# A change to a kernel

A Trainium2 kernel in Tile. Each change is traced through the code before it is run; then its result is given, and at the end why.

## The inputs

From the reference program:

~~~python
D_MODEL = 2048
BATCH = 1
SEQ = 256
DEPTH = 1
DEC_BATCH = 8
DEC_SEQ = 1
PAST_LEN = 2048
PAGE_SIZE = 128
D_MIX = D_MODEL
D_GROUP = D_MIX // 4
RWKV_D = D_GROUP
RWKV_HD = 64
RWKV_H = RWKV_D // RWKV_HD
RWKV_R_DECAY = 96
RWKV_R_A = 96
RWKV_R_GATE = 256
RWKV_PROJ = 3 * RWKV_D + RWKV_R_DECAY + RWKV_R_A + RWKV_R_GATE
RWKV_SPLITS = (RWKV_D, 2 * RWKV_D, 3 * RWKV_D, 3 * RWKV_D + RWKV_R_DECAY, 3 * RWKV_D + RWKV_R_DECAY + RWKV_R_A)
RWKV_LN_EPS = 64e-5
S5_D = D_GROUP
S5_CH = 16
S5_G = S5_D // S5_CH
S5_N = 64
GDN_D = D_GROUP
GDN_HD = 128
GDN_H = GDN_D // GDN_HD
GDN_CONV = 4
GDN_CHUNK = 64
GDN_PROJ = 4 * GDN_D + 2 * GDN_H
LRU_D = D_MIX - RWKV_D - S5_D - GDN_D
LRU_BLOCKS = 8
LRU_BS = LRU_D // LRU_BLOCKS
LRU_CONV = 4
LRU_C = 8.0
LRU_PROJ = 2 * LRU_D
IN_SPLITS = (RWKV_PROJ, RWKV_PROJ + S5_D, RWKV_PROJ + S5_D + GDN_PROJ)
N_IN = RWKV_PROJ + S5_D + GDN_PROJ + LRU_PROJ
D_FF = 5632
FFN_CONV = 3
NORM_EPS = 1e-6
F32 = jnp.float32
~~~

The reference program's inputs, by name, type and shape:

~~~text
x_prompt: float32 [1, 256, 2048]
x_sample: float32 [8, 1, 2048]
c_prompt: float32 [1, 2048]
c_sample: float32 [8, 2048]
state_rwkv_wkv: float32 [1, 8, 8, 64, 64]
state_rwkv_shift: float32 [1, 8, 1984]
state_s5_re: float32 [1, 8, 32, 64]
state_s5_im: float32 [1, 8, 32, 64]
state_gdn: float32 [1, 8, 4, 128, 128]
state_gdn_conv: float32 [1, 8, 3, 1536]
state_lru_h: float32 [1, 8, 512]
state_lru_conv: float32 [1, 8, 3, 512]
state_ffn_conv: float32 [1, 8, 2, 11264]
ada_w: float32 [1, 2048, 12288]
ada_b: float32 [1, 12288]
norm1_g: float32 [1, 2048]
norm2_g: float32 [1, 2048]
final_g: float32 [2048]
w_in: float32 [1, 2048, 5576]
w_out: float32 [1, 2048, 2048]
rwkv_mu: float32 [1, 1984]
rwkv_w0: float32 [1, 512]
rwkv_w_up: float32 [1, 96, 512]
rwkv_a0: float32 [1, 512]
rwkv_a_up: float32 [1, 96, 512]
rwkv_g_up: float32 [1, 256, 512]
rwkv_k_k: float32 [1, 512]
rwkv_k_a: float32 [1, 512]
rwkv_r_k: float32 [1, 8, 64]
rwkv_ln_w: float32 [1, 512]
rwkv_ln_b: float32 [1, 512]
s5_lambda_re: float32 [1, 32, 64]
s5_lambda_im: float32 [1, 32, 64]
s5_log_dt: float32 [1, 32]
s5_b_re: float32 [1, 32, 64, 16]
s5_b_im: float32 [1, 32, 64, 16]
s5_c_re: float32 [1, 32, 16, 64]
s5_c_im: float32 [1, 32, 16, 64]
s5_d: float32 [1, 512]
s5_glu_w: float32 [1, 512, 512]
s5_glu_b: float32 [1, 512]
gdn_conv_w: float32 [1, 4, 1536]
gdn_a_log: float32 [1, 4]
gdn_dt_bias: float32 [1, 4]
gdn_norm_w: float32 [1, 128]
lru_conv_w: float32 [1, 4, 512]
lru_conv_b: float32 [1, 512]
lru_wr: float32 [1, 8, 64, 64]
lru_br: float32 [1, 512]
lru_wi: float32 [1, 8, 64, 64]
lru_bi: float32 [1, 512]
lru_lambda: float32 [1, 512]
ffn_w_up: float32 [1, 2048, 11264]
ffn_conv_w: float32 [1, 3, 11264]
ffn_conv_b: float32 [1, 11264]
ffn_w_down: float32 [1, 5632, 2048]
~~~

## The kernel

This version passes the check below. Parts that the changes do not touch are left out, as marked.

~~~python
import math
from functools import partial
from itertools import chain
from contextlib import ExitStack, contextmanager
import numpy as np
import concourse.bass as bass
import concourse.tile as tile
from concourse import mybir
F32 = mybir.dt.float32
F32R = mybir.dt.float32r
I32 = mybir.dt.int32
AF = mybir.ActivationFunctionType
OP = mybir.AluOpType
PSUM = bass.MemoryType.PSUM
D = 2048
LP = 256
NB = 8
NT = LP + NB
P = 128
KT = D // P
DFF = 5632
FT = DFF // P
UNIT = 8
SLOT = 4 * NT
CH = 128
RC = 64
LOG2E = 1.4426950408889634
MAGIC = 12582912.0
TWO_PI = 2.0 * math.pi
EXP_H = math.exp(-0.5)
def _fm(v):
# ... lines 32 to 47 stand in the diff
    c2 = np.float32(np.round(float(c2) * 2.0 ** 21) / 2.0 ** 21)
    c3 = np.float32(TWO_PI - float(c1) - float(c2))
    return float(c1), float(c2), float(c3)
def _constants():
    s = np.arange(P)[:, None]
    t = np.arange(P)[None, :]
    one = np.float32
    parts = {
        "ident": (s == t).astype(one),
        "blk": (s // 64 == t // 64).astype(one),
        "incl": (s <= t).astype(one),
        "strict": (s < t).astype(one),
    }
    for r in (128, 64):
        parts[f"lvl{r}"] = ((s % r // 32 == t[:, :r // 2] // 16) & (s // 16 % 2 == 1)).astype(one)
    parts["tri64"] = np.concatenate([s % 64 < t[:, :64], s % 64 <= t[:, :64]], 1).astype(one)
    parts["low"] = -np.concatenate([s % 32 // 8 == 2, s % 32 // 8 == 1], 1).astype(one)
    parts["eq8"] = (s % 8 == np.arange(8)[None, :]).astype(one)
    parts["iota"] = np.broadcast_to(np.arange(64, dtype=one)[None, :], (P, 64))
    vals = [1e-6, 1e-12, 64e-5, math.pi / 2, math.log(128.0 ** -0.5)]
    parts["val"] = np.broadcast_to(np.array(vals, dtype=one)[None, :], (P, len(vals)))
    return parts
def _where(parts):
    at, n = {}, 0
    for k, v in parts.items():
        at[k] = (n, v.shape[1])
        n += v.shape[1]
    return at, n
_IN_BLOCKS = 44
def _in_columns():
    cols = []
    base_s5 = 1984
    base_gdn = base_s5 + 512
    base_lru = base_gdn + 2056
    for i in range(4):
        cols.append(list(range(base_s5 + i * P, base_s5 + (i + 1) * P)))
    for i in range(8):
        cols.append(list(range(base_lru + i * P, base_lru + (i + 1) * P)))
    cols.append(list(range(1536, 1632)) + [-1] * 32)
    cols.append(list(range(1632, 1728)) + list(range(base_gdn + 2048, base_gdn + 2056)) + [-1] * 24)
    for i in range(2):
        cols.append(list(range(1728 + i * P, 1728 + (i + 1) * P)))
    for first in (512, 0, 1024):
        for i in range(4):
            cols.append(list(range(first + i * P, first + (i + 1) * P)))
    for first in (512, 0, 1024, 1536):
        for i in range(4):
            cols.append(list(range(base_gdn + first + i * P, base_gdn + first + (i + 1) * P)))
# ... lines 96 to 134 left out
def _ada_cols(m):
    t = m.reshape(m.shape[:-1] + (6, KT, P))
    first = []
    for j in range(8):
        first += [t[..., 0, 2 * j, :], t[..., 0, 2 * j + 1, :], t[..., 1, 2 * j, :], t[..., 1, 2 * j + 1, :]]
    rest = [t[..., s, k, :] for s in (2, 3, 4, 5) for k in range(KT)]
    return np.concatenate(first + rest, -1)
# ... lines 142 to 154 left out
def _layout(inputs):
# ... lines 156 to 161 left out
    a["x"] = np.ascontiguousarray(x.T.reshape(KT, P, NT).transpose(1, 0, 2))
    c = np.concatenate([i["c_prompt"], i["c_sample"]], 0)
    a["c"] = np.ascontiguousarray(c.T.reshape(KT, P, 9).transpose(1, 0, 2))
    aw = _ada_cols(i["ada_w"][0]).reshape(D, 96, 4, 32)
    early = aw[:, :32].reshape(8, 2, P, 8, 4, 4, 32).transpose(3, 0, 2, 1, 5, 4, 6)
    late = aw[:, 32:].reshape(KT, P, 4, 16, 2, 2, 32).transpose(2, 0, 4, 1, 5, 3, 6)
    a["ada"] = np.concatenate([early.reshape(64, P, 1024), late.reshape(128, P, 1024)], 0)
    w = np.concatenate([_pick(i["w_in"][0], col) for col in _in_columns()], 1)
    w = w.reshape(KT, P, _IN_BLOCKS, P)
    first = np.stack([w[k, :, n] for k, n in _wave()], 0)
    rest = w[:, :, WAVE:].transpose(2, 0, 1, 3).reshape(-1, P, P)
    a["win"] = _stream(np.concatenate([first, rest], 0))
    wo = i["w_out"][0].reshape(4, 4, P, KT, P)[[1, 3, 0, 2]].reshape(16, P, KT, P)
# ... lines 175 to 177 left out
    up = _ff_cols(i["ffn_w_up"][0]).reshape(KT, P, 2 * FT, P)
    a["wup"] = _stream(up.transpose(2, 0, 1, 3).reshape(-1, P, P))
    dn = i["ffn_w_down"][0].reshape(FT, P, KT, P)
# ... lines 181 to 189 left out
    for k, name in enumerate(("lru_wr", "lru_wi")):
# ... lines 191 to 211 left out
_OUT_SHAPES = {
    "o_y": (P, KT, NT),
    "o_rw": (P, 4, 64), "o_rws": (P, 4, NB, 64),
    "o_rsh": (P, 16, 9),
    "o_s5": (P, 2, 16, 9),
    "o_gd": (P, 4, P), "o_gds": (P, 4, NB, P),
    "o_gc": (P, 12, 3), "o_gcs": (P, 12, 3, NB),
    "o_lh": (P, 4, 9),
    "o_lc": (P, 4, 3), "o_lcs": (P, 4, 3, NB),
    "o_fc": (P, 88, 10), "o_fcs": (P, 88, NB),
}
def _unlayout(o):
    y = o["o_y"].transpose(2, 1, 0).reshape(NT, D)
    yp, ys = y[None, :LP], y[LP:, None]
    rw = o["o_rw"].reshape(2, 64, 4, 64).transpose(2, 0, 1, 3).reshape(1, 1, 8, 64, 64)
    rws = o["o_rws"].reshape(2, 64, 4, NB, 64).transpose(3, 2, 0, 1, 4).reshape(1, NB, 8, 64, 64)
    rsh = np.zeros((9, 1984), np.float32)
    for n, cols in enumerate(_rwkv_cols()):
        idx = np.array(cols)
        ok = idx >= 0
        rsh[:, idx[ok]] = o["o_rsh"][ok, n, :].T
    s5 = o["o_s5"].transpose(1, 3, 2, 0).reshape(2, 9, 32, 64)
    gd = o["o_gd"].transpose(1, 0, 2)[None, None]
    gds = o["o_gds"].transpose(2, 1, 0, 3)[None]
    def ungdn(v):
        return np.concatenate([v[..., 512:1024], v[..., 0:512], v[..., 1024:]], -1)
    gcp = ungdn(o["o_gc"].transpose(2, 1, 0).reshape(3, 1536))[None, None]
    gcs = ungdn(o["o_gcs"].transpose(3, 2, 1, 0).reshape(NB, 3, 1536))[None]
    lh = o["o_lh"].transpose(2, 1, 0).reshape(9, 512)
    lc = o["o_lc"].transpose(2, 1, 0).reshape(1, 1, 3, 512)
    lcs = o["o_lcs"].transpose(3, 2, 1, 0).reshape(1, NB, 3, 512)
    def unff(v):
        t = v.reshape(v.shape[:-1] + (FT, 2, P))
        return np.moveaxis(t, -2, -3).reshape(v.shape)
    fc = unff(o["o_fc"].transpose(2, 1, 0).reshape(10, 2 * DFF))
    fcp = fc[None, None, :2]
    fcs = np.stack([unff(o["o_fcs"].transpose(2, 1, 0).reshape(NB, 2 * DFF)), fc[2:]], 1)[None]
    c = np.ascontiguousarray
    return tuple(c(v) for v in (
        yp, ys,
        rw, rsh[None, :1], s5[0][None, :1], s5[1][None, :1], gd, gcp, lh[None, :1], lc, fcp,
        rws, rsh[None, 1:], s5[0][None, 1:], s5[1][None, 1:], gds, gcs, lh[None, 1:], lcs, fcs))
_HEADS = (slice(0, 64), slice(64, 128))
# ... lines 255 to 263 stand in the diff
FILL_O = (8, 4)
WEAVE = 2
ADA_AT = 8
POOL_PAIRS = (3, 6)
class _Kernel:
    def __init__(self, ctx, tc, a):
        self.ctx, self.tc, self.a = ctx, tc, a
        nc = self.nc = tc.nc
        self.V, self.S, self.T, self.G = nc.vector, nc.scalar, nc.tensor, nc.gpsimd
        self.const = ctx.enter_context(tc.tile_pool(name="const", bufs=1))
        self.acc = ctx.enter_context(tc.tile_pool(name="acc", bufs=4, space=PSUM))
        self.adaps = ctx.enter_context(tc.tile_pool(name="adaps", bufs=1, space=PSUM))
        self.mxps = ctx.enter_context(tc.tile_pool(name="mxps", bufs=3, space=PSUM))
        self.wp = ctx.enter_context(tc.tile_pool(name="wp", bufs=WP))
        self.hp = ctx.enter_context(tc.tile_pool(name="hl", bufs=HL))
        self.small = ctx.enter_context(tc.tile_pool(name="small", bufs=2))
        self.filler = iter(())
    def constants(self):
        nc, a = self.nc, self.a
        parts = _constants()
        at, n = _where(parts)
        cst = self.const.tile([P, n], F32, name="cst")
        self.c = {k: cst[:, o:o + w] for k, (o, w) in at.items()}
        at, n = _PRM
        prm = self.const.tile([P, n], F32, name="prm")
        nc.sync.dma_start(prm, a["prm"])
        nc.sync.dma_start(cst, a["cst"])
        self.p = {k: prm[:, o:o + w] for k, (o, w) in at.items()}
        self.eps = {k: self.c["val"][:, j:j + 1] for j, k in enumerate(("n", "l2", "ln", "hpi", "qs"))}
        ones = self.const.tile([P, P], F32, name="ones")
        self.V.memset(ones, 1.0)
        self.ones = ones
    def A(self, name, *dims, pool=None):
        n = int(np.prod(dims))
        pool = pool or self.ap
        t = pool.tile([P, SLOT], F32, name=name, tag=pool.name)
        return _shape(t[:, :n], dims)
    def B(self, *dims):
        t = self.trp.tile([P, 16 * P], F32, name="big")
        return _shape(t[:, :int(np.prod(dims))], dims)
    def mx(self, name, *dims):
        t = self.mxps.tile([P, 512], F32, name=name, tag="mx")
        n = int(np.prod(dims))
        return _shape(t[:, :n], dims)
    def sm(self, name, *dims):
        n = int(np.prod(dims))
        w, tag, bufs = [c for c in _SMALL if n <= c[0]][0]
        t = self.keep.tile([P, w], F32, name=name, tag=tag, bufs=bufs)
        return _shape(t[:, :n], dims)
    def packed(self, name, *shapes):
        sizes = [int(np.prod(d)) for d in shapes]
        t = self.sm(name, sum(sizes))
        at = np.cumsum([0] + sizes)
        return [_shape(t[:, at[j]:at[j + 1]], d) for j, d in enumerate(shapes)]
    def blk(self, name, n):
        return self.hf.tile([P, 2 * NT + 2], F32, name=name, tag="hf")[:, :n]
    def mul(self, o, x, y):
        self.V.tensor_tensor(o, x, y, op=OP.mult)
    def add(self, o, x, y):
        self.V.tensor_tensor(o, x, y, op=OP.add)
# ... lines 324 to 332 left out
    def act(self, o, x, f, bias=0.0, scale=1.0):
        return self.S.activation(o, x, f, bias=bias, scale=scale)
# ... lines 335 to 384 left out
    def s5_tables(self):
# ... lines 386 to 388 left out
        def t(name, n):
            used[0] += n
            return scratch[:, used[0] - n:used[0]]
        dense = []
        for j, name in enumerate(("state", "z")):
            dense.append(_shape(self.zp.tile([P, 512], F32, name=name), (2, 16, 16)))
# ... lines 395 to 401 left out
        r, k, s, c = t("r", 32), t("k", 32), t("s", 16), t("c", 16)
        th2 = t("th2", 32)
        self.V.tensor_copy(th2[:, :16], th)
        self.ts(th2[:, 16:], th, 4.0)
        self.reduce_2pi(r, th2, k)
        yield
        self.sincos(s, c, r[:, :16], k[:, :16])
        pw = self.s5pw = self.sm("s5pw", 5, 2, 16)
        t1, t2, t3 = t("t1", 16), t("t2", 16), t("t3", 16)
        self.V.memset(pw[:, 0, 0, :], 1.0)
        self.V.memset(pw[:, 0, 1, :], 0.0)
        self.mul(pw[:, 1, 0, :], mg[:, :16], c)
        self.mul(pw[:, 1, 1, :], mg[:, :16], s)
        for d, (u, v) in ((2, (1, 1)), (3, (2, 1)), (4, (2, 2))):
            self.cmul(pw[:, d, 0, :], pw[:, d, 1, :], pw[:, u, 0, :], pw[:, u, 1, :],
                      pw[:, v, 0, :], pw[:, v, 1, :], t1, t2)
        fre, fim, den = t("fre", 16), t("fim", 16), t("den", 16)
        lr, li = p["s5lr"], p["s5li"]
        self.mul(t1, lr, lr)
        self.mul(t2, li, li)
        self.add(t1, t1, t2)
        self.V.reciprocal(den, t1)
        self.ts(t3, pw[:, 1, 0, :], 1.0, op0=OP.subtract)
        self.mul(t1, t3, lr)
        self.mul(t2, pw[:, 1, 1, :], li)
        self.add(t1, t1, t2)
        self.mul(fre, t1, den)
        self.mul(t1, pw[:, 1, 1, :], lr)
        self.mul(t2, t3, li)
        self.sub(t1, t1, t2)
        self.mul(fim, t1, den)
        naim = _shape(t("naim", 80), (5, 16))
        self.ts(naim, pw[:, :, 1, :], -1.0)
        yield
        half = [(slice(64 * e, 64 * e + 64), slice(16 * e, 16 * e + 16)) for e in range(2)]
        work = self.A("s5w", 1024)
        x = [_shape(work[:, 256 * j:256 * j + 256], (16, 16)) for j in range(2)]
        res = [_shape(work[:, 512 + 256 * j:768 + 256 * j], (16, 16)) for j in range(2)]
        bb = dense[0]
        pads = [self.A(n, 2, 16, 32) for n in ("bbp", "cp")]
        for v in pads:
# ... lines 443 to 452 stand in the diff
        def inputs():
            self.cmul(res[0], res[1], dense[0][:, 0], dense[0][:, 1], b16(fre), b16(fim), *x)
            for ri in range(2):
                self.V.tensor_copy(bb[:, ri], res[ri])
            self.ts(dense[1][:, 1], dense[1][:, 1], -1.0)
            for v, o in ((bb, bbp), (dense[1], cp)):
                for h, c in half:
                    self.copy(o[h, :, :, c], v[h])
            for h in range(2):
                for ri in range(2):
                    self.copy(ab[h][ri][:, :, 3, :], bbp[:, ri, 8 * h:8 * h + 8])
        def powered(tau):
            self.cmul(res[0], res[1], bb[:, 0], bb[:, 1], b16(pw[:, 3 - tau, 0]), b16(pw[:, 3 - tau, 1]), *x)
            for ri in range(2):
                for g, qs in enumerate(both):
                    for h, c in half:
                        self.copy(ab[g][ri][h, :, tau, c], res[ri][h, qs])
        def turned(h, ri, g):
            ps = self.mx("wbps", 4, P)
# ... lines 472 to 488 stand in the diff
            for h, c in half:
                self.copy(self.s5ca[0][h, :, d - 1, c], res[0][h])
                for g, qs in enumerate(both):
                    self.copy(ca[g][h, :, d - 1, c], res[1][h, qs])
        open_ps = {}
# ... lines 494 to 499 stand in the diff
                mm = [(bbp[:, ri, q16], cp[:, ri, q16]) for ri in range(2)]
                mm.append((self.c["ident"][:, 0:32], diag[:, q16]))
                for n, (l, m) in enumerate(mm):
                    self.T.matmul(o[:, 32 * tau:32 * tau + 32], l, m, start=n == 0, stop=n == 2,
                                  tile_position=(0, 32 * tau))
                if tau < 3:
                    for ri in range(2):
                        self.T.matmul(o[:, 32 * tau + 32:], bbp[:, ri, q16],
                                      self.s5ca[ri][:, q16][:, 0:3 - tau].rearrange("p t c -> p (t c)"),
                                      start=ri == 0, stop=ri == 1, tile_position=(0, 32 * tau))
            if j == 3:
                for tau in range(4):
                    rows = slice(32 * tau, 32 * tau + 32)
                    self.copy(tz[h][rows, 4 * g:4 * g + 4, 32 * tau:], ps[rows, :, 32 * tau:])
# ... lines 514 to 521 stand in the diff
                self.ts(rh, r[:, 16:], q, op0=OP.add)
                self.ts(rh, rh, q, op0=OP.subtract)
                self.sub(rl, r[:, 16:], rh)
                self.mul(rot["rho"], iota, r[:, 16:, None].to_broadcast([P, 16, 64]))
                self.mul(rot["cos"], iota, rh[:, :, None].to_broadcast([P, 16, 64]))
            elif step == 1:
                self.reduce_2pi(rot["cos"], rot["cos"], rot["rho"], near=rot["rho"])
            elif step == 2:
                self.mul(rot["rho"], iota, rot["rl"][:, :, None].to_broadcast([P, 16, 64]))
                self.add(rot["cos"], rot["cos"], rot["rho"])
            elif step == 3:
                self.sincos(rot["sin"], rot["cos"], rot["cos"], rot["rho"])
            else:
                self.V.tensor_copy(rot["rho"], mg[:, 16:, None].to_broadcast([P, 16, 64]))
                self.V.memset(rot["rho"][:, :, 0:1], 0.0)
                self.s5cos, self.s5sin, self.s5rho = rot["cos"], rot["sin"], rot["rho"]
        iota = self.c["iota"][:, None, :].to_broadcast([P, 16, 64])
        steps = [inputs] + [partial(powered, tau) for tau in range(3)] + [partial(outputs, d) for d in range(1, 5)]
        steps += [partial(rotation, n) for n in range(5)]
        turns = [partial(turned, h, ri, g) for h in range(2) for ri in range(2) for g in range(2)]
        turns += [partial(toeplitz, h, g, j) for h in range(2) for g in range(2) for j in range(4)]
        yield steps, turns
    def s5(self):
        nc, p = self.nc, self.p
        U = self.A("s5u", 4, NT, pool=self.xp)
        for n in range(4):
            self.copy(U[:, n], self.proj(n))
        Up = U[:, :, :LP].rearrange("p n (j t) -> p n j t", t=4)
        h0, fin, sb = self.sm("s5h0", 2, 16, NB), self.sm("s5fin", 2, 16, 9), self.sm("s5sb", 2, 16, NB)
        nc.gpsimd.dma_start(h0, self.a["s5h0"])
        t1, t2 = self.sm("s5t1", 8, NB), self.sm("s5t2", 8, NB)
        flat = lambda v: v.rearrange("p a b -> p (a b)")
        Z = self.A("s5z", 4, NT, pool=self.xp)
        Zp = Z[:, :, :LP].rearrange("p n (j t) -> p n j t", t=4)
        for h in range(2):
            qs = slice(8 * h, 8 * h + 8)
            U4 = self.A("u4", 8, 80)
            self.V.memset(U4[:, :, 0:8], 0.0)
            self.V.memset(U4[:, :, 72:80], 0.0)
            for i in range(4):
                src = slice(32 * i, 32 * i + 32)
# ... lines 563 to 570 left out
            for g in range(2):
                gs, ga = slice(4 * g, 4 * g + 4), slice(8 * h + 4 * g, 8 * h + 4 * g + 4)
                ps = [self.mx("s5bp", 4, 72) for _ in range(2)]
# ... lines 574 to 602 left out
            for i in range(4):
                ps = self.mx("s5yp", 2, 72)
                for n in range(2):
                    q8 = 4 * n + i
                    q16 = 8 * h + q8
                    mm = [(self.s5ca[ri][:, q16].rearrange("p t c -> p (t c)"), HS[ri][:, q8, 0:72]) for ri in range(2)]
                    mm.append((self.s5tz[h][:, q8], U4[:, q8, 0:72]))
                    for j, (l, r) in enumerate(mm):
# ... lines 611 to 628 left out
    def lru(self):
# ... lines 630 to 657 left out
        for k, (o, b) in enumerate(((r, "lbr"), (ig, "lbi"))):
# ... lines 659 to 684 left out
    def conv(self, o, ps, w, b=None):
# ... lines 686 to 710 left out
    def shifted_steps(self, n, o):
        ps = yield from self.proj_steps(n)
        j = n - 12
        both = self.blk("raw", 2 * NT + 1)
# ... lines 715 to 722 left out
    def rsqrt(self, o, ps, bias, ebias=0.0, scale=1.0):
        self.act(o, ps, AF.Ln, bias=bias, scale=scale)
        self.act(o, o, AF.Exp, scale=-0.5, bias=ebias)
    def rwkv_in(self):
# ... lines 727 to 735 left out
        for j in range(4):
            raw = self.shifted(12 + j, xl[:, j])
            if j == 1:
                self.ab = self.sm("gab", NT)
                self.V.tensor_copy(self.ab[96:104], raw[96:104, 1:])
# ... lines 741 to 755 left out
        for n in range(4):
            for c in range(4):
                t = slice(RC * c, RC * c + RC)
                self.V.tensor_tensor_scan(cum[:, n, t], self.ones[:, :RC], sg[:, n, t], 0.0, op0=OP.mult, op1=OP.add)
# ... lines 760 to 772 left out
        sq = self.A("rsq", 4, NT)
        for n in range(4):
            self.shifted(16 + n, k[:, n])
            self.ts(kk[:, n], k[:, n], p["kk"][:, n:n + 1])
            self.act(sq[:, n], kk[:, n], AF.Square)
        for n in range(4):
            ps = self.mx("kkps", NT)
            self.T.matmul(ps, self.c["blk"], sq[:, n], start=True, stop=True)
            self.act(sq[:, n], ps, AF.Ln, bias=self.eps["l2"])
        self.act(sq, sq, AF.Exp, scale=-0.5)
        self.mul(kk, kk, sq)
        self.ts(oka, p["ka"], -1.0, 1.0, op0=OP.mult, op1=OP.add)
        for n in range(4):
            self.ts(sq[:, n], aa[:, n], p["ka"][:, n:n + 1], oka[:, n:n + 1], op0=OP.mult, op1=OP.add)
        self.mul(k, k, sq)
# ... lines 788 to 798 left out
    def rwkv_rv(self, d):
# ... lines 800 to 824 left out
        for n in range(4):
            yield from self.shifted_steps(24 + n, v[:, n])
            ps = self.mx("bonps", NT)
            self.T.matmul(ps, self.c["blk"], bon[:, n], start=True, stop=True)
# ... lines 829 to 847 left out
    def tri_inverse(self, LT, X, XT, M, nm):
# ... lines 849 to 853 left out
        D, Y = (_shape(dy[:, 256 * j:256 * j + 256], (16, 16)) for j in range(2))
        pr = _shape(self.zp.tile([P, 384], F32, name="mat", bufs=3)[:, :256], (16, 16))
# ... lines 856 to 879 left out
        G = M // 2
# ... lines 881 to 884 left out
        for u in range(0, M, G):
            z = _shape(self.zp.tile([P, 8 * P], F32, name="tz", bufs=2)[:, :G * R], (G, R))
# ... lines 887 to 905 left out
        for w in (32, 64)[:R // 64]:
            at = [(slice(b, b + w), slice(b + w, b + 2 * w)) for b in range(0, P, 2 * w)]
            zs = []
            for u in range(0, M, G):
                z = _shape(self.zp.tile([P, 8 * P], F32, name="tz", bufs=2)[:, :G * w], (G, w))
# ... lines 911 to 937 left out
    def rwkv_tri(self, d):
        AR, Bt = d["AR"], d["Bt"]
        LT, X, XT = (self.B(16, RC) for j in range(3))
# ... lines 941 to 950 left out
    def rwkv_core(self, d):
        nc = self.nc
        AR, Kt, Bt, tok, end, fin, XT, Y = (d[x] for x in ("AR", "Kt", "Bt", "tok", "end", "fin", "XT", "Y"))
        S1 = _shape(self.zp.tile([P, 512], F32, name="state", bufs=1)[:, :256], (4, RC))
# ... lines 955 to 959 left out
        for c in range(4):
            for g in range(2):
# ... lines 962 to 969 left out
                m = _shape(self.zp.tile([P, 384], F32, name="mat", bufs=3), (2, 3, RC))
# ... lines 971 to 977 left out
                rhs = _shape(self.zp.tile([P, P], F32, name="rhs", bufs=3), (2, RC))
# ... lines 979 to 983 left out
                un = _shape(self.zp.tile([P, P], F32, name="un", bufs=3), (2, RC))
# ... lines 985 to 1004 left out
    def rows(self, *xs):
        t = _shape(self.zp.tile([P, P], F32, name="rowin", tag="rhs", bufs=3), (4, 4, 8))
        if len(xs) < 4:
            self.V.memset(t, 0.0)
        for j, x in enumerate(xs):
            self.V.tensor_copy(t[:, :, j], x)
        ps = self.mx("rowps", P)
# ... lines 1012 to 1017 left out
    def rows_split(self, x, j):
        ps = self.rows(x, x, x)
        hi, o = (self.zp.tile([P, P], F32R, name="rowk", tag="un", bufs=3) for _ in range(2))
# ... lines 1021 to 1023 left out
    def rows_apart(self, rows, dtype=F32):
        o = _shape(self.ap.tile([P, SLOT], dtype, name="rowv", tag="A")[:, :NB * P], (NB, P))
# ... lines 1026 to 1028 left out
    def vectors(self):
        t = _shape(self.zp.tile([P, 8 * P], F32, name="tz", bufs=2), (4, NB, 32))
# ... lines 1031 to 1034 left out
        ps = self.mx(name, w)
# ... lines 1036 to 1043 left out
    def rwkv_samples(self, d, Y):
# ... lines 1045 to 1047 left out
        for e, h in enumerate(half):
            self.V.tensor_copy(own(2 * e)[h], s["kk"][h])
            self.mul(own(2 * e + 1)[h], s["r"][h], s["w"][h])
        st = [self.A("rst", 2, NB, 64) for _ in range(2)]
# ... lines 1052 to 1057 left out
        ps = self.mx("rsts", 4, 2, NB)
        ident = self.c["ident"].rearrange("p (n e c) -> p n e c", n=4, e=2)
        for e, h in enumerate(half):
# ... lines 1061 to 1067 left out
        self.T.matmul(pd, self.c["blk"], dots, start=True, stop=True)
# ... lines 1069 to 1091 left out
    def rwkv_out(self, d, Y):
        p = self.p
        t = self.A("rot", 4, NT)
        for n in range(4):
            ps = self.mx("lnps", NT)
            self.T.matmul(ps, self.c["blk"], Y[:, n], start=True, stop=True)
            self.stt(Y[:, n], ps, -1.0 / 64.0, Y[:, n])
            self.act(t[:, n], Y[:, n], AF.Square)
            yield
        for n in range(4):
            ps = self.mx("lnps2", NT)
            self.T.matmul(ps, self.c["blk"], t[:, n], start=True, stop=True)
# ... lines 1104 to 1112 left out
    def gdn_state(self):
# ... lines 1114 to 1121 left out
        ps = self.mx("gtps", 3, 8)
        for j, (o, w) in enumerate(((0, P), (P, P), (2 * P, NB))):
            self.T.transpose(ps[:w, j], self.ab[96:104, o:o + w], self.c["ident"][96:104, 96:104])
            self.copy(gt[:w, j], ps[:w, j])
        y, sp, be, t1, t2, t3, ea, g = self.packed("gsm", *[(3, 4)] * 8)
# ... lines 1127 to 1133 left out
        ps = self.mx("gcps", 2, 4)
        self.T.matmul(ps, self.c["incl"], g[:, 0:2], start=True, stop=True)
        self.copy(gc, ps)
        ps = self.mx("gtot", 2, 4)
        self.T.matmul(ps, self.ones, g[:, 0:2], start=True, stop=True)
# ... lines 1139 to 1142 left out
        for j, v in enumerate((g, be)):
            self.mul(own[0:NB, j], v[0:NB, 2, :, None].to_broadcast([NB, 4, NB]), eye)
        ps = self.mx("gsps", 2, 4, NB)
        self.T.matmul(ps, self.ones[0:NB], own[0:NB], start=True, stop=True)
# ... lines 1147 to 1150 left out
    def gdn_blocks(self, d):
        cv0, pre, cw = (d[k] for k in ("cv0", "pre", "cw"))
        raw = self.sm("graw", 12, 11)
        for j, nm in enumerate("kqv"):
# ... lines 1155 to 1168 left out
    def gdn_norm(self, x, b):
        sq = self.A("gsq", 4, NT)
        self.act(sq, x, AF.Square)
        for n in range(4):
            ps = self.mx("gnps", NT)
            self.T.matmul(ps, self.ones, sq[:, n], start=True, stop=True)
            self.act(sq[:, n], ps, AF.Ln, bias=self.eps["n"])
        self.act(sq, sq, AF.Exp, scale=-0.5, bias=b)
        self.mul(x, x, sq)
    def gdn_k(self, d):
        nc = self.nc
        g, gc, be, k = (d[x] for x in ("g", "gc", "be", "k"))
# ... lines 1181 to 1194 left out
        both = self.B(2, 8, P)
        LT, X, XT = both[:, 0], both[:, 1], self.B(8, P)
        strict4 = self.c["strict"][:, None, :].to_broadcast([P, 4, P])
        for c in range(2):
# ... lines 1199 to 1206 left out
            bm = _shape(self.zp.tile([P, 512], F32, name="z"), (4, P))
# ... lines 1208 to 1212 left out
        kc, EG, DT, be, tail, gend, nbe, k, q, v = (
            d[x] for x in ("kc", "EG", "DT", "be", "tail", "gend", "nbe", "k", "q", "v"))
# ... lines 1215 to 1243 left out
    def gdn_core(self, d):
# ... lines 1245 to 1247 left out
        S = _shape(self.zp.tile([P, 512], F32, name="state", bufs=1), (4, P))
        for c in range(2):
# ... lines 1250 to 1261 left out
            vn = _shape(vn, (4, P))
# ... lines 1263 to 1280 left out
    def gdn_samples(self, d, Y):
# ... lines 1282 to 1291 left out
        ps = self.mx("gmts", 4, 4, NB)
# ... lines 1293 to 1302 left out
        self.T.matmul(pd, self.ones, kq, start=True, stop=True)
# ... lines 1304 to 1306 left out
        K1, D1 = (self.rows_split(x, j) for j, x in enumerate((s["k"], dl)))
# ... lines 1308 to 1318 left out
    def gdn_out(self, d, Y):
        t = self.A("got", 4, NT)
        self.act(t, Y, AF.Square)
        self.fill(FILL_O[0])
        for n in range(4):
            ps = self.mx("gonp", NT)
            self.T.matmul(ps, self.ones, t[:, n], start=True, stop=True)
# ... lines 1326 to 1331 left out
    def stream(self, name):
        unit = None
        for i in range(self.a[name].shape[0]):
            w = self.wp.tile([P, UNIT * P], F32, name="w")
            self.nc.sync.dma_start(w, self.a[name][i])
            for u in range(0, UNIT, PART):
                hi = self.hp.tile([P, PART * P], F32R, name="whi")
                lo = self.hp.tile([P, PART * P], F32R, name="wlo")
                v = w[:, u * P:(u + PART) * P]
# ... lines 1341 to 1343 left out
                for j in range(PART):
# ... lines 1345 to 1350 left out
        self.T.matmul(ps, w[0], x[0], start=start, stop=False)
        self.T.matmul(ps, w[0], x[1], start=False, stop=False)
        self.T.matmul(ps, w[1], x[0], start=False, stop=stop)
    def hl(self):
        h = self.hh.tile([P, KT * NT], F32R, name="xhi")
        l = self.hh.tile([P, KT * NT], F32R, name="xlo")
        return _shape(h, (KT, NT)), _shape(l, (KT, NT))
    def proj(self, n):
        if n < WAVE:
            return self.first[n]
        return self.drain(self.proj_steps(n))
    def proj_steps(self, n):
        ps = self.acc.tile([P, 512], F32, name=f"acc_p{n}", tag="acc")[:, :NT]
        for k in range(KT):
            self.mm3(ps, next(self.win), (self.h[0][:, k], self.h[1][:, k]), k == 0, k == KT - 1)
            yield
        for _ in range(self.ada_after.get(n, 0)):
            self.ada(1)
# ... lines 1369 to 1371 left out
    def drain(gen):
        while True:
            try:
                next(gen)
# ... lines 1376 to 1378 left out
    def weave(a, b, n):
        done = object()
        while True:
            some = False
            for g in [a] * n + [b]:
                if next(g, done) is not done:
# ... lines 1385 to 1388 left out
    def fill(self, n):
        for _ in range(n):
            next(self.filler, None)
    def ada_steps(self):
        for j in range(8):
            ps = self.adaps.tile([P, 512], F32, name="adaps")[:, :P]
            for u in range(0, 8, 2):
                ws = [self.ada_unit(8 * j + u + v) for v in range(2)]
                for k in (2 * u + 2, 2 * u + 3, 2 * u, 2 * u + 1):
                    for g in range(4):
                        at = 512 * (k % 2) + 128 * g
                        self.last_ada = self.T.matmul(ps[32 * g:32 * g + 32], self.cs[:, k],
                                                      ws[k // 2 - u][:, at:at + P], start=k == 2,
                                                      stop=k == KT - 3, tile_position=(0, 32 * g))
# ... lines 1403 to 1406 left out
        for j in range(4):
            ps = self.adaps.tile([P, 512], F32, name="adaps")
            for u in range(32):
                w = self.ada_unit(64 + 32 * j + u)
                k = u // 2
                for v in range(2):
                    g = 32 * (u % 2 * 2 + v)
                    self.T.matmul(ps[g:g + 32], self.cs[:, k], w[:, 512 * v:512 * v + 512],
                                  start=k == 0, stop=k == KT - 1, tile_position=(0, g))
                if u % 4 == 3 and u < 31:
                    yield
            self.ada_end(ps, self.blk("part", 512), slice(32 + 16 * j, 48 + 16 * j))
            yield
    def ada_unit(self, n):
        w = self.wp.tile([P, UNIT * P], F32, name="w")
        self.nc.sync.dma_start(w, self.a["ada"][n])
        return w
    def ada_end(self, ps, part, at):
        n = at.stop - at.start
        self.V.transpose(part, ps)
        bias = self.p["adab"][:, at, None].to_broadcast([P, n, 9])
        self.add(self.mod[:, at], _shape(part, (n, 32))[:, :, 0:9], bias)
    def ada(self, n):
        for _ in range(int(n)):
            next(self.ada_gen, None)
    def norm_stat(self, ps):
        r = self.const.tile([P, NT], F32, name="rstd")
        self.act(r, ps, AF.Ln, bias=self.eps["n"], scale=1.0 / D)
        self.act(r, r, AF.Exp, scale=-0.5)
        return r
    def modulated(self, j, rstd, am, sh):
        x = self.x[j // 2][:, 2 * (j % 2):2 * (j % 2) + 2]
        at = slice(2 * j, 2 * j + 2)
        hi, lo = self.h[0][:, at], self.h[1][:, at]
        hf = _shape(self.blk("hf", 2 * NT), (2, NT))
        self.mul(hf, x, rstd[:, None, :].to_broadcast([P, 2, NT]))
        self.mul(hf[:, :, LP:], hf[:, :, LP:], am[:, :, 1:])
        self.add(hf[:, :, LP:], hf[:, :, LP:], sh[:, :, 1:])
        for u in range(2):
            self.act(hf[:, u, :LP], hf[:, u, :LP], AF.Identity, bias=sh[:, u, 0:1], scale=am[:, u, 0:1])
        self.copy(hi, hf)
        self.sub(lo, hf, hi.bitcast(F32))
    def modulated_early(self, j, am, sh):
        x = self.x[j // 2][:, 2 * (j % 2):2 * (j % 2) + 2]
        at = slice(2 * j, 2 * j + 2)
        hi, lo = self.h[0][:, at], self.h[1][:, at]
        hf = _shape(self.blk("hf", 2 * NT), (2, NT))
        self.mul(hf[:, :, LP:], x[:, :, LP:], am[:, :, 1:])
        self.add(hf[:, :, LP:], hf[:, :, LP:], sh[:, :, 1:])
        self.V.tensor_copy(hi[:, :, LP:], hf[:, :, LP:])
        for o in (hi, hf):
            for u in range(2):
                self.act(o[:, u, :LP], x[:, u, :LP], AF.Identity, bias=sh[:, u, 0:1], scale=am[:, u, 0:1])
        for u in range(2):
            last = self.V.tensor_tensor(lo[:, u], hf[:, u], hi[:, u].bitcast(F32), op=OP.subtract)
        return last
    def scales(self, am, sc, g):
        self.stt(am, sc, 1.0, g[:, :, None].to_broadcast([P, g.shape[1], 9]), op0=OP.add, op1=OP.mult)
# ... lines 1465 to 1475 stand in the diff
        traced = self.nc.cur_bb.bb.instructions
        n = len(traced)
        yield
        prev = {}
        for i in list(traced)[n:]:
            if i.engine in (e.engine for e in (self.T, self.V, self.S)):
                if i.engine in prev:
                    self.tc.add_manual_dep(i, prev[i.engine].name, mybir.DependencyInfo(
                        mybir.DependencyClass.NoSync, mybir.DependencyReason.DATA), reason="in_order")
                prev[i.engine] = i
    def start(self):
        nc = self.nc
        cT = _shape(self.zp.tile([P, 512], F32, name="z")[:, :KT * 9], (KT, 9))
        nc.sync.dma_start(cT, self.a["c"])
        self.constants()
        cs = self.const.tile([P, KT * 32], F32, name="cs")
        self.V.memset(cs, 0.0)
        self.cs = _shape(cs, (KT, 32))
        self.act(self.cs[:, :, 0:9], cT, AF.Silu)
        mod = self.const.tile([P, 96 * 9], F32, name="mod")
        self.mod = _shape(mod, (96, 9))
        self.ada_gen = self.ada_steps()
        self.x = [self.A("x", 4, NT, pool=self.xp) for i in range(4)]
        for i in range(4):
            nc.gpsimd.dma_start(self.x[i], self.a["x"][:, 4 * i:4 * i + 4])
        self.win = self.stream("win")
        with self.in_order():
            self.wave()
        late = self.A("late", WAVE - 4, NT, pool=self.xp)
        for n in range(4, WAVE):
            self.copy(late[:, n - 4], self.first[n])
            self.first[n] = late[:, n - 4]
# ... lines 1508 to 1519 stand in the diff
        def products(n):
            nonlocal at
            for _ in range(n):
                if len(ready) <= PART and at + len(ready) < len(order):
                    ready.extend(next(self.win) for _ in range(PART))
# ... lines 1525 to 1558 stand in the diff
    def mixers(self):
        with self.tc.issue_after(self.modulation.ins):
            ys = [self.s5(), self.lru()]
        r = self.rwkv_in()
        g = self.gdn_state()
        rv, gb = self.rwkv_rv(r), self.gdn_blocks(g)
        self.filler = chain(rv, gb)
        self.rwkv_tri(r)
        self.drain(rv)
        Y = self.rwkv_core(r)
        ys.append(Y)
        while "k" not in g:
            next(gb)
        tail = self.weave(gb, chain(self.rwkv_samples(r, Y), self.rwkv_out(r, Y)), WEAVE)
        self.filler = chain(tail, self.out_first(ys))
        self.gdn_k(g)
        self.drain(tail)
        self.gdn_qv(g)
        Y = self.gdn_core(g)
        self.gdn_samples(g, Y)
        self.gdn_out(g, Y)
        self.split(self.y[0][:, 12:], self.y[1][:, 12:], Y)
        self.drain(self.filler)
    def out_first(self, ys):
        nc = self.nc
        self.y = self.hl()
        self.wo = self.stream("wout")
        self.x = [self.A("x", 4, NT, pool=self.xp) for i in range(4)]
        for i in range(3):
            at = slice(4 * i, 4 * i + 4)
            self.split(self.y[0][:, at], self.y[1][:, at], ys[i])
            yield
        for n in range(KT):
            x, x0 = self.x[n // 4][:, n % 4], self.blk("x0", NT)
            nc.gpsimd.dma_start(x0, self.a["x"][:, n])
            ps = yield from self.out_steps(range(12))
            self.gated(x, x0, ps, self.mod[:, 32 + n])
            self.ada(n % 4 == 3)
            yield
    def out_steps(self, ks):
        ps = self.acc.tile([P, 512], F32, name="acc", tag="acc")[:, :NT]
        for k in ks:
            self.mm3(ps, next(self.wo), (self.y[0][:, k], self.y[1][:, k]), k == ks[0], k == ks[-1])
            yield
        return ps
    def out_last(self):
        for n in range(KT):
# ... lines 1606 to 1624 left out
    def square_in(self, x, n):
        sq = self.blk("sqx", NT)
        self.act(sq, x, AF.Square)
        if n == 0:
            self.ss = self.ssp.tile([P, NT], F32, name="ss")
            self.G.tensor_copy(self.ss, sq)
        elif n < KT - 1:
            self.G.tensor_tensor(self.ss, self.ss, sq, op=OP.add)
        self.last_sq = sq
    def total(self):
        ps = self.mx("ssq", NT)
        self.T.matmul(ps, self.ones, self.ss, start=True, stop=False)
        self.T.matmul(ps, self.ones, self.last_sq, start=False, stop=True)
        return ps
    def ffn_state(self):
        nc = self.nc
        cw = self.p["fcw"].rearrange("p (k n) -> p k n", n=88)
        for k, t in enumerate(self.fpre):
            self.G.tensor_tensor(t, t, cw[:, k, :, None].to_broadcast([P, 88, NB]), op=OP.mult)
        self.G.tensor_tensor(self.fpre[0], self.fpre[0], self.fpre[1], op=OP.add)
    def ffn_tiles(self):
        self.act_parts = [self.ffp.tile([P, FT * NT], F32R, name=n) for n in ("ahi", "alo")]
        self.xa = [_shape(t[:, (FT - 17) * NT:(FT - 17) * NT + KT * (NT + 10)], (KT, NT + 10)) for t in self.act_parts]
        self.am2 = _shape(self.ffp.tile([P, KT * 9], F32, name="am2"), (KT, 9))
        self.scales(self.am2, self.mod[:, 64:80], self.p["n2"])
        sh = _shape(self.ffp.tile([P, KT * 10], F32, name="sh2"), (KT, 10))
# ... lines 1651 to 1654 left out
        self.G.tensor_tensor(lo, sh, hi.bitcast(F32), op=OP.subtract)
    def ffn(self):
        nc = self.nc
        self.h = self.hl()
        rstd = self.norm_stat(self.total())
        up = self.stream("wup")
        ahi, alo = (_shape(t, (FT, NT)) for t in self.act_parts)
        raw = _shape(self.ffp.tile([P, 880], F32, name="fraw"), (88, 10))
        cw = self.p["fcw"].rearrange("p (k n) -> p k n", n=88)
        def block(pair, w):
            ps = self.acc.tile([P, 512], F32, name="acc", tag="acc")[:, :w]
            for k in range(KT):
                self.mm3(ps, next(up), (pair[0][:, k], pair[1][:, k]), k == 0, k == KT - 1)
            return ps
        first = [block(self.xa, NT + 10) for m in range(FIRST)]
# ... lines 1670 to 1672 left out
        for f in range(FT):
            gv = _shape(self.blk("gv", 2 * NT), (2, NT))
            for u in range(2):
                m = 2 * f + u
                if m < FIRST:
                    sh = self.small.tile([P, 9], F32, name="sh")
                    self.copy(sh, first[m][:, NT:NT + 9])
                    ps = self.blk("up", NT)
                    self.mul(ps, first[m][:, :NT], rstd)
# ... lines 1682 to 1691 left out
            self.ada(f % 6 == 5)
# ... lines 1693 to 1697 left out
        for n in range(KT):
            x = self.x[n // 4][:, n % 4]
            ps = self.acc.tile([P, 512], F32, name="acc", tag="acc")[:, :NT]
            for k in range(FT):
                self.mm3(ps, next(dn), (ahi[:, k], alo[:, k]), k == 0, k == FT - 1)
# ... lines 1703 to 1717 left out
    def run(self):
# ... lines 1719 to 1724 left out
        self.ada_after = {n: 1 for n in range(WAVE, 44) if n % 2 or n % 12 == ADA_AT}
# ... lines 1726 to 1738 left out
        self.fpre = [_shape(fpre.tile([P, 88 * NB], F32, name=f"fpre{k}"), (88, NB)) for k in range(2)]
# ... lines 1740 to 1747 left out
class _Halves:
    def __init__(self, tiles):
        self.tiles = tiles
    def __getitem__(self, at):
        return self.tiles[at[1] // 8][:, at[1] % 8]
def _shape(t, dims):
    if len(dims) <= 1:
        return t
    names = "abcd"[:len(dims)]
    pat = "p (" + " ".join(names) + ") -> p " + " ".join(names)
    return t.rearrange(pat, **{names[j]: dims[j] for j in range(len(dims) - 1)})
# ... lines 1759 to 1763 left out
    at, n = {}, 0
    for k, w in _PRM_WIDTHS:
        at[k] = (n, w)
# ... lines 1767 to 1784 left out
~~~

## The check

Each version is built for the chip and then run in the instruction-level simulator with its race detector on. The run must end, and the outputs must be finite and agree with the reference within bounds. A version can fail by a data race, a semaphore race, a deadlock, NaN or inf, wrong values, a read of memory that it has not written, or a refusal by the build. The simulator fills memory that was never written with NaN and refuses most reads of bytes that still belong to an earlier tile. Tile gives a tile its slot at its first write; tiles of one tag take their slots in the order in which the code first writes them, while other ready work may be reordered; a deadlock over slots is found when the kernel is built. The race detector takes semaphore waits and drains, with what follows from them, as order. Queue order serves between TensorE's matmuls and transposes, except in the row-tile case below; on another engine it does not order a compute instruction's write after an earlier compute instruction's read, whatever the distance. It also counts as data races, when nothing orders them, two engines on one PSUM bank and 32-partition quadrant, reads included; two matmuls from different row tiles of one tiling mode into one bank and quadrant; and two Pool instructions in which different Q7 cores both read or both write the same 16 partitions, the cores being counted from each operand's start partition. A wait on an engine's compute instruction covers its earlier compute instructions. Most reads of SBUF or PSUM bytes last written under another tensor's name are refused, padding included.

## Change 1, to the kernel above

~~~diff
--- before.py
+++ after.py
@@ -32,16 +32,7 @@
     v = np.asarray(v)
     return v.reshape(-1, P).T
 def _wave():
-    late = [(k, n) for k in range(KT - 2) for n in range(4, WAVE)]
-    order = [(k, n) for k in range(KT - 2) for n in range(4)]
-    at, step = len(late) - 4 - 16, order[48:]
-    order[48:] = late[:at]
-    for j, x in enumerate(step):
-        order += [x, late[at + j]]
-    order += late[at + 8:]
-    for k in (KT - 2, KT - 1):
-        order += [(k, n) for n in range(WAVE)]
-    return order
+    return [(k, n) for k in range(KT) for n in range(WAVE)]
 def _two_pi_parts():
     c1 = np.float32(6.28125)
     c2 = np.float32(np.float64(TWO_PI) - np.float64(c1))
@@ -255,9 +246,9 @@
 _SMALL = ((32, "ks", 16), (96, "km", 7), (288, "kl", 6))
 PART, WP, HL, NA = 4, 6, 3, 12
 WAVE, FIRST = 6, 4
-STEPS = (0, 1, 2, 3, 5, 7, 9, 11, 24, 25, 25, 26, 26)
-TURNS = tuple(range(6, 14)) + (13, 14, 15, 15, 16, 17, 17, 18, 19, 19, 20, 21, 21, 22, 23, 23)
-LAG, EACH, LAST = 4, 2, 7
+STEPS = (0, 2, 4, 6, 8, 10, 12, 14, 24, 25, 25, 26, 26)
+TURNS = (12, 13, 13, 14, 14, 15, 15, 16, 17, 17, 18, 18, 19, 20, 20, 21, 22, 22, 23, 23, 24, 25, 25, 26)
+LAG, EACH = 6, 3
 FILL_TRI = {"r": (10, 9, 6, 6, 6), "g": (8, 6, 6, 6, 6)}
 FILL_R = (1, 4, 5)
 FILL_G = (8, 6)
@@ -443,10 +434,14 @@
             self.G.memset(v, 0.0)
         bbp, cp = pads
         ab = [[self.A(f"ab{ri}", 8, 4, 32) for ri in range(2)] for h in range(2)]
-        for v in chain(*ab):
+        diag = self.A("s5dd", 16, 32)
+        ca = [self.A(f"ca{h}", 8, 4, 32) for h in range(2)]
+        tz = [self.A("tz0", 8, P), ab[1][1].rearrange("p a b c -> p a (b c)")]
+        for v in (*chain(*ab), work, diag, *ca, tz[0]):
             self.G.memset(v, 0.0)
+        self.s5tz = tz
         self.s5wb = [self.B(16, P) for ri in range(2)]
-        self.s5ca = [self.B(16, 4, 32), None]
+        self.s5ca = [self.B(16, 4, 32), _Halves(ca)]
         self.G.memset(self.s5ca[0], 0.0)
         b16 = lambda v: v[:, :, None].to_broadcast([P, 16, 16])
         both = (slice(0, 8), slice(8, 16))
@@ -472,17 +467,8 @@
             for j in range(4):
                 self.T.transpose(ps[:, j], ab[h][ri][:, 4 * g + j].rearrange("p t c -> p (t c)"), self.c["ident"])
             self.copy(self.s5wb[ri][:, 8 * h + 4 * g:8 * h + 4 * g + 4], ps)
-        ca, tz = [], []
-        def out_tiles():
-            ca.extend(self.A(f"ca{h}", 8, 4, 32) for h in range(2))
-            tz.extend(self.A(f"tz{h}", 8, P) for h in range(2))
-            for v in ca + tz:
-                self.G.memset(v, 0.0)
-            self.s5ca[1], self.s5tz = _Halves(ca), tz
-        diag = self.A("s5dd", 16, 32)
         def outputs(d):
-            if not ca:
-                out_tiles()
+            if d == 1:
                 self.mul(diag, self.c["ident"][:, None, 0:32].to_broadcast([P, 16, 32]),
                          p["s5d"][:, :, None].to_broadcast([P, 16, 32]))
             self.cmul(res[0], res[1], b16(pw[:, d, 0]), b16(naim[:, d]), dense[1][:, 0], dense[1][:, 1], *x)
@@ -494,6 +480,8 @@
         def toeplitz(h, g, j):
             ps = open_ps[0] if j else self.mx("tzps", 4, P)
             open_ps[0] = ps
+            if h and not g + j:
+                self.G.memset(tz[1], 0.0)
             q16 = 8 * h + 4 * g + j
             for tau in range(4):
                 o = ps[32 * tau:32 * tau + 32, j]
@@ -514,8 +502,8 @@
         rot = {}
         def rotation(step):
             if step == 0:
-                for n in ("cos", "sin", "rho"):
-                    rot[n] = self.A(n, 16, 64)
+                for n, v in zip(("cos", "sin", "rho"), chain(*ab)):
+                    rot[n] = v.rearrange("p a (b e) c -> p (a b) (e c)", b=2)
                 rh, rl = t("rh", 16), t("rl", 16)
                 rot["rl"] = rl
                 q = 3072.0
@@ -1465,11 +1453,12 @@
     def sum_squares(self):
         ps = self.mx("ssq", NT)
         for i in range(4):
-            sq = self.A("sq", 4, NT)
-            self.act(sq, self.x[i], AF.Square)
-            self.add(sq[:, 0:2], sq[:, 0:2], sq[:, 2:4])
+            sq = [_shape(self.blk("sq", 2 * NT), (2, NT)) for _ in range(2)]
             for u in range(2):
-                self.T.matmul(ps, self.ones, sq[:, u], start=i + u == 0, stop=i + u == 4)
+                self.act(sq[u], self.x[i][:, 2 * u:2 * u + 2], AF.Square)
+            self.add(sq[0], sq[0], sq[1])
+            for u in range(2):
+                self.T.matmul(ps, self.ones, sq[0][:, u], start=i + u == 0, stop=i + u == 4)
         return ps
     @contextmanager
     def in_order(self):
@@ -1508,12 +1497,13 @@
     def wave(self):
         tables = self.s5_tables()
         next(tables)
+        self.h = self.hl()
         self.ada(3)
         ps = self.sum_squares()
         self.ada(1)
         rstd = self.norm_stat(ps)
-        self.h = self.hl()
         self.first = [self.acc.tile([P, 512], F32, name="acc", tag="acc")[:, :NT] for n in range(4)]
+        self.first += [self.mx("accx", NT) for n in range(4, WAVE)]
         order, at, ready = _wave(), 0, []
         def scaled(i):
             self.mul(self.x[i], self.x[i], rstd[:, None, :].to_broadcast([P, 4, NT]))
@@ -1525,34 +1515,30 @@
                 k, m = order[at]
                 at += 1
                 self.mm3(self.first[m], ready.pop(0), (self.h[0][:, k], self.h[1][:, k]), k == 0, k == KT - 1)
-        for j in range(8):
-            for q in range(4 if j else 0):
-                Q = 4 * j - 4 + q
-                if Q == 0:
-                    ready += [next(self.win) for _ in range(PART)]
-                self.ada(1)
-                if Q * EACH >= LAG:
-                    products(EACH if j < 7 else LAST)
-                for t in [t for t, n in zip(turns, TURNS) if n == Q]:
-                    t()
-                if q == 3:
-                    break
-                for t in [t for t, n in zip(steps, STEPS) if n == Q]:
-                    t()
-            if j == 0:
-                scaled(0)
-            elif j == 6:
-                self.first += [self.mx("accx", NT) for n in range(4, WAVE)]
+        def modulate(j):
             m = self.mod[:, 4 * j:4 * j + 4]
             am = _shape(self.small.tile([P, 18], F32, name="am"), (2, 9))
             self.scales(am, m[:, 2:4], self.p["n1"][:, 2 * j:2 * j + 2])
             self.modulation = self.modulated_early(j, am, m[:, 0:2])
+        for j in range(8):
+            for q in range(4 if j else 0):
+                Q = 4 * j - 4 + q
+                self.ada(1)
+                if q == 3:
+                    modulate(j)
+                now = [t for t, n in zip(turns, TURNS) if n == Q]
+                for t in now[:-1]:
+                    t()
+                if Q * EACH >= LAG:
+                    products(EACH)
+                for t in now[-1:] + [t for t, n in zip(steps, STEPS) if n == Q]:
+                    t()
             if j == 0:
+                scaled(0)
+                ready += [next(self.win) for _ in range(PART)]
+                modulate(0)
                 next(tables)
                 steps, turns = next(tables)
-            elif j < 7:
-                for t in [t for t, n in zip(steps, STEPS) if n == 4 * j - 1]:
-                    t()
             if j < 3:
                 scaled(j + 1)
         products(len(order) - at)
~~~

### Trace

1. Hunks in order.
   - `_wave()` becomes plain k-major order: 16 × 6 = 96 pairs.
   - STEPS, TURNS, LAG and EACH change, and LAST goes.
   - `s5_tables`: `diag`, `ca` and `tz[0]` are created early and cleared on Pool, `work` is cleared too, and `tz[1]` becomes a view of `ab[1][1]`.
   - `out_tiles` goes. `toeplitz` clears `tz[1]`. `rotation` takes its three arrays from `ab`.
   - `sum_squares` uses two `hf` tiles instead of one A tile.
   - `wave`: `hl()` moves up, both `accx` tiles (tag mx) are named at the start, and modulation moves before the products at q == 3.

2. Weight order. The host packs `first = np.stack([w[k, :, n] for k, n in _wave()], 0)`, and the kernel pops in the same `_wave()` order. Blocks total 96 + 16·38 = 704 = 88 units of 8. Each m sees k = 0 first and k = 15 last, so `k == 0` and `k == KT - 1` open and close each bank correctly.

3. Does a product read `h` before it is written in the trace? `Q * EACH >= LAG` holds from Q = 2. After step Q, 3(Q−1) products are issued. Q = 2 issues (0,0) to (0,2); Q = 3 issues (0,3) to (0,5). Pair 12j is the first with k = 2j and is issued at Q = 4j+2, while `modulate(j)` runs at Q = 4j−1. For j = 3 that is 14 against 11. At the end, 26 steps give 78 products; the final 18 cover k = 13, 14 and 15, after `modulate(7)` at Q = 27. No product comes too early.

4. Modulation against ada. Each early group has four pairs of units. `ada(3)` and `ada(1)` match group 0 as in the old schedule, and each Q adds one. The advance at q == 3 still precedes `modulate(j)`. The yield lines 1403 to 1406 are left out, but the number of advances before each modulation equals the old one. `scaled(0)` precedes `modulate(0)`, and scaled(1), (2), (3) run at the ends of j = 0, 1, 2, scaled(1) before x[1] is used at j = 2.

5. Weight slots. `ready` starts at 4. The first product extends it to 8, and the next extension comes when 4 are left, so the older group has been consumed. Two groups are live, and HL = 3 suffices. At `at` = 92 with 4 ready, 96 < 96 is false, so exactly 96 are drawn and `proj_steps(6)` begins at the right block. One win `w` held half-read plus two ada units fit in WP = 6.

6. PSUM. acc 4 + adaps 1 + mxps 3 = 8 banks. `ssq` is read by `norm_stat` and then dead. The `accx` tiles are first written at Q = 3 and stay live until the `late` copies, leaving one mx slot for the turns. Can a turn need two? `turned` uses one `wbps` and copies it out; `toeplitz` keeps `tzps` from j = 0 to 3 and copies at j == 3 before the next is written. `now[:-1]`, products, `now[-1:]` preserves the turn order, and products allocate no mx tile. The release is always earlier in engine order than the next write, so the single slot cycles without a cycle of waits. The slots come from a free pool, so the held `accx` slots are simply skipped.

7. After the wave, `s5bp` needs two mx tiles. The `late` copies come first in the code and depend only on finished products, so they free the banks; s5 also needs `first[0..3]` complete. The third slot is no trap.

8. Turn and step coverage. TURNS has 24 entries for 8 + 16 turns; STEPS has 13. All values lie in 0 to 26, and the loop visits Q = 0 to 27, with steps also run at q == 3. No reader of `ab`, `cp`, `s5ca` or `diag` comes ahead of its writer.

9. Aliases. `chain(*ab)` gives ab00, ab01, ab10, ab11; `zip` takes the first three for cos, sin, rho. Their last transposes are at Q ≤ 16, and rotation starts at Q = 24. ab11 is cleared in toeplitz(1,0,0), turn index 16, at Q = 22; its copy comes at turn 19, Q = 23. Could Pool clear ab11 while TensorE still reads it? It is the same tile, so Tile records the write after read and makes Pool wait. The copies into `tz[1]` likewise wait for the memset. The name is unchanged, so no foreign bytes are read. ab11 and the three rotation tiles are disjoint.

10. View shapes. (8,4,32) to (8,128): strides 32 and 1 merge. "p a (b e) c -> p (a b) (e c)": a stride 128, b 64, e 32, c 1, giving a dense (16,64). Both are expressible. `_Halves(ca)` indexes tiles of eight as before.

11. Slots in ap: work 1, pads 2, ab 4, diag 1, ca 2, tz0 1 = 11, under NA = 12. The scratch allocation is in unseen lines. The old code had 12 of these live at outputs(1), Q = 5, before any transpose at Q = 6 could free an `ab`; under `in_order` a scratch tile in ap would have made 13, so scratch is elsewhere, and even there 12 would fit. The `sq` tiles no longer occupy ap.

12. `sum_squares`: each `sq` is (2, NT) = 528 of 530 columns. ScalarE writes both, VectorE adds into `sq[0]`, and TensorE reads it. Are two hf slots available? In ffn, `gv` for u = 0 lives across the write of `up` for u = 1, so hf has at least two there, and likely in the wave too. Nothing else takes hf inside this loop, and the next two squares wait only for the add and the matmuls earlier in order. Start at i+u == 0 and stop at 4 are unchanged.

13. Memsets. Pool clears SBUF only, whole tiles from partition 0, so the Q7 cores own the same partitions throughout. `work` is cleared before `cmul` writes it, a tracked write after write. `diag` is cleared and then fully written by the mul at d == 1. `hl()` moved earlier writes nothing, so it takes no slot sooner.

14. Forecast: no fault is found. The riskiest new access is Pool clearing `ab[1][1]` as `tz[1]`, closed by the transposes ending at Q = 16 and the tracked dependency on one tile. Next is the single free mx bank, closed by `if j == 3:` with its copy before another `tzps`. Residual doubt lies in the left-out scratch and pool lines. The version should pass.

Verdict before the run: it passes the check (chance of passing: 86 in 100).

### Result

The version passed the check. It also gave the right result on a Trainium2 chip.

## Why change 1 passed

A near version deadlocked:

~~~text
DeadlockException: Deadlock detected!
Tile z_3742 (needed by I-3806, InstMemset from kernel.py::854) is waiting for a slot of tag 'z' (without tag= or offset=, a tile's tag is its name) of pool 'zp' (bufs=1); all of that tag's slots are held by z_125.
Tile s5dd_358 (needed by I-735, InstTensorTensor from kernel.py::312) is waiting for a slot of tag 'A' of pool 'A' (bufs=12); all of that tag's slots are held by ab0_346, ab0_348, ab1_347, ab1_349, bbp_342, ca0_727, ca1_728, cp_343, s5t_122, s5w_341, tz0_729, tz1_730.
[cut]
~~~

From that version to this one (the hunks that bear on the fault; 4 others are left out):

~~~diff
--- before.py
+++ after.py
@@ -435,8 +435,12 @@
         bbp, cp = pads
         ab = [[self.A(f"ab{ri}", 8, 4, 32) for ri in range(2)] for h in range(2)]
-        for v in chain(*ab):
+        diag = self.A("s5dd", 16, 32)
+        ca = [self.A(f"ca{h}", 8, 4, 32) for h in range(2)]
+        tz = [self.A("tz0", 8, P), ab[1][1].rearrange("p a b c -> p a (b c)")]
+        for v in (*chain(*ab), work, diag, *ca, tz[0]):
             self.G.memset(v, 0.0)
+        self.s5tz = tz
         self.s5wb = [self.B(16, P) for ri in range(2)]
-        self.s5ca = [self.B(16, 4, 32), None]
+        self.s5ca = [self.B(16, 4, 32), _Halves(ca)]
         self.G.memset(self.s5ca[0], 0.0)
         b16 = lambda v: v[:, :, None].to_broadcast([P, 16, 16])
@@ -464,15 +468,6 @@
                 self.T.transpose(ps[:, j], ab[h][ri][:, 4 * g + j].rearrange("p t c -> p (t c)"), self.c["ident"])
             self.copy(self.s5wb[ri][:, 8 * h + 4 * g:8 * h + 4 * g + 4], ps)
-        ca, tz = [], []
-        def out_tiles():
-            ca.extend(self.A(f"ca{h}", 8, 4, 32) for h in range(2))
-            tz.extend(self.A(f"tz{h}", 8, P) for h in range(2))
-            for v in ca + tz:
-                self.G.memset(v, 0.0)
-            self.s5ca[1], self.s5tz = _Halves(ca), tz
-        diag = self.A("s5dd", 16, 32)
         def outputs(d):
-            if not ca:
-                out_tiles()
+            if d == 1:
                 self.mul(diag, self.c["ident"][:, None, 0:32].to_broadcast([P, 16, 32]),
                          p["s5d"][:, :, None].to_broadcast([P, 16, 32]))
@@ -486,4 +481,6 @@
             ps = open_ps[0] if j else self.mx("tzps", 4, P)
             open_ps[0] = ps
+            if h and not g + j:
+                self.G.memset(tz[1], 0.0)
             q16 = 8 * h + 4 * g + j
             for tau in range(4):
@@ -506,6 +503,6 @@
         def rotation(step):
             if step == 0:
-                for n in ("cos", "sin", "rho"):
-                    rot[n] = self.A(n, 16, 64)
+                for n, v in zip(("cos", "sin", "rho"), chain(*ab)):
+                    rot[n] = v.rearrange("p a (b e) c -> p (a b) (e c)", b=2)
                 rh, rl = t("rh", 16), t("rl", 16)
                 rot["rl"] = rl
~~~

The tightest place is tag `A` of pool `A`, with 12 slots. The near version's message lists all 12 holders: `s5t_122`, `s5w_341`, `bbp`, `cp`, four `ab`, two `ca`, and `tz0`, `tz1`. `s5dd_358` was the thirteenth, needed by I-735. There `outputs(1)` called `out_tiles()`, whose memsets took slots for `ca` and `tz`, before its `diag` product. The near version's STEPS and TURNS are not printed; if they are those of the passing version, `outputs(1)` runs at Q = 8 and the transposes that release `ab` start at Q = 12. The likely rest of the cycle is this: VectorE, kept in code order by `in_order`, stops at the `diag` product. TensorE cannot reach the transposes, since its earlier ada matmuls need VectorE's later `ada_end`. The wait of `z_3742` is likely a consequence.

The passing version makes `tz[1]` a view of `ab[1][1]`, so the live set is s5t 1, s5w 1, pads 2, ab 4, diag 1, ca 2, tz0 1 = 12, exactly full. Rotation also reuses three `ab` tiles, so it adds none. The memset of `tz[1]` at Q = 22 follows the last transposes at Q = 16 as a tracked write after read on one tile.

The kernel before the change also asked for 13, at Q = 5. Its first transposes, at Q = 6 and 7, likely needed nothing from VectorE behind the `diag` product, so TensorE could free an `ab` tile. The deciding rule, one slot per live tile of a tag, comes from the message and the checker's stated slot rule.

The trace in hindsight. Step 11 is the deciding one, and it miscounts. "11, under NA = 12" is false: `s5t_122` sits in tag `A`, so 12 are live. "The old code had 12 of these live" omits the same tile; 13 were wanted. "so scratch is elsewhere" is false, as the holder `s5t_122` shows; 13 wanted tiles did not rule it out, likely because TensorE could run ahead of VectorE and free `ab`. Its fallback, "even there 12 would fit", is right and closes the risk. The scratch line was left out, so that part was a guess. Step 12 inferred the hf slot count from ffn, with the pool line unseen; the pass settles that it builds. Steps 3 and 9 recount correctly. Step 14 ranked aliasing first without naming that it saves the thirteenth slot.

To carry over. When a change delays the reads that release tiles of a tag, count every live tile of that tag at the next first write, scratch included. Then check whether the releasing engine can get there without the engine that waits for the slot.
